# A change to a kernel

A Trainium2 kernel in raw Bass for eight cores. Each change is traced through the code before it is run; then its result is given, and at the end why.

## The inputs

From the reference program:

~~~python
D_MODEL = 4096
BATCH = 4
SEQ = 2048
DEPTH = 1
DEC_BATCH = 128
DEC_SEQ = 4
PAST_LEN = 16384
PAGE_SIZE = 128
N_MEM = 256
D_POOL = 3 * D_MODEL // 8
D_CONV = 3 * D_MODEL // 8
D_XATTN = D_MODEL - D_POOL - D_CONV
N_XHEADS = 4
XHEAD_DIM = D_XATTN // N_XHEADS
POOL_WINDOWS = (2, 4, 8, 16)
N_POOL_GROUPS = len(POOL_WINDOWS)
POOL_GROUP = D_POOL // N_POOL_GROUPS
POOL_STATE = max(POOL_WINDOWS) - 1
CONV_WIDTH = 31
CONV_STATE = CONV_WIDTH - 1
D_IN = 2 * D_POOL + 3 * D_CONV + 2 * D_XATTN
EPS = 1e-6
kernel_name = "pool_conv_memory_hybrid_step"
def setup_inputs(seed: int = 0) -> dict:
    key = jax.random.key(seed)
    ks = jax.random.split(key, 24)
    f32 = jnp.float32
    nrm = lambda k, shape, scale: jax.random.normal(k, shape, f32) * scale
    return {
        "x_prompt": nrm(ks[0], (BATCH, SEQ, D_MODEL), 1.0),
        "mem_prompt": nrm(ks[1], (BATCH, N_MEM, D_MODEL), 1.0),
        "x_sample": nrm(ks[2], (DEC_BATCH, DEC_SEQ, D_MODEL), 1.0),
        "cache_mem_k": nrm(ks[3], (DEPTH, DEC_BATCH, N_MEM, N_XHEADS, XHEAD_DIM), 1.0),
        "cache_mem_v": nrm(ks[4], (DEPTH, DEC_BATCH, N_MEM, N_XHEADS, XHEAD_DIM), 1.0),
        "state_pool": nrm(ks[5], (DEPTH, DEC_BATCH, POOL_STATE, D_POOL), 1.0),
        "state_conv": nrm(ks[6], (DEPTH, DEC_BATCH, CONV_STATE, D_CONV), 0.5),
        "norm_g": 1.0 + nrm(ks[7], (DEPTH, D_MODEL), 0.02),
        "mem_norm_g": 1.0 + nrm(ks[8], (DEPTH, D_MODEL), 0.02),
        "w_in": nrm(ks[9], (DEPTH, D_MODEL, D_IN), D_MODEL ** -0.5),
        "w_mem_k": nrm(ks[10], (DEPTH, D_MODEL, D_XATTN), D_MODEL ** -0.5),
        "w_mem_v": nrm(ks[11], (DEPTH, D_MODEL, D_XATTN), D_MODEL ** -0.5),
        "w_pool": nrm(ks[12], (DEPTH, N_POOL_GROUPS, POOL_GROUP, POOL_GROUP), POOL_GROUP ** -0.5),
        "pool_scale": 1.0 + nrm(ks[13], (DEPTH, D_POOL), 0.02),
        "w_dw": nrm(ks[14], (DEPTH, CONV_WIDTH, D_CONV), CONV_WIDTH ** -0.5),
        "b_dw": nrm(ks[15], (DEPTH, D_CONV), 0.01),
        "conv_ln_g": 1.0 + nrm(ks[16], (DEPTH, D_CONV), 0.02),
        "conv_ln_b": nrm(ks[17], (DEPTH, D_CONV), 0.01),
        "w_pw": nrm(ks[18], (DEPTH, D_CONV, D_CONV), D_CONV ** -0.5),
        "w_out": nrm(ks[19], (DEPTH, D_MODEL, D_MODEL), D_MODEL ** -0.5),
        "final_norm_g": 1.0 + nrm(ks[20], (D_MODEL,), 0.02),
    }
~~~

## The kernel

This version passes the check below. Parts that the changes do not touch are left out, as marked.

~~~python
import contextlib
import collections
import numpy as np
import concourse.bass as bass
import concourse.mybir as mybir
from concourse.bass_utils import run_bass_kernel_spmd
F32 = mybir.dt.float32
BF16 = mybir.dt.bfloat16
AF = mybir.ActivationFunctionType
ALU = mybir.AluOpType
AX = mybir.AxisListType
ENGS = ("pe", "act", "dve", "pool", "sp")
NCORES = 8
D = 4096
NPR = 1024
NH = 32
NS = 64
NT = NPR + NH + NS
# ... lines 19 to 21 left out
C_G, C_MG, C_PSC, C_BDW, C_LNG, C_LNB, C_WDW, C_INV, C_END = 0, 32, 64, 76, 88, 100, 112, 484, 548
U_U, U_GA, U_V, U_GG, U_GB, U_Q, U_GC = 0, 12, 24, 36, 48, 60, 68
NSLOT = 6
# ... lines 25 to 39 left out
class Sched:
# ... lines 41 to 60 left out
    def _sem(self, key):
        if key not in self.sems:
            self.sems[key] = self.stack.enter_context(self.nc.semaphore("s%d" % self.nsem))
# ... lines 64 to 71 left out
    def deps(self, eng, r, w):
        need = {}
        def add(ev):
            key, val, src = ev
            if src == eng and eng == "pe":
                return
            if val > need.get(key, 0):
                need[key] = val
        for b in r:
            for ev in b.w:
                add(ev)
            if b.psum:
                for ev in b.r:
                    if ev[2] != eng:
                        add(ev)
        for b in w:
            for o in [b] + b.alias:
                for ev in o.w:
                    add(ev)
                for ev in o.r:
                    add(ev)
        for key, val in need.items():
            self._wait(eng, key, val)
# ... lines 95 to 102 left out
    def op(self, eng, fn, r=(), w=(), wa=(), t=0.0):
        self.deps(eng, r, tuple(w) + tuple(wa))
        key = ("eng", eng)
        sem = self._sem(key)
        self.cnt[key] += 1
        fn(self.h[eng]).then_inc(sem, 1)
        self._mark((key, self.cnt[key], eng), r, w, wa)
        self.t[eng] += t
    def dma(self, eng, fn, r=(), w=(), wa=(), sembuf=None):
        self.deps(eng, r, tuple(w) + tuple(wa))
        sb = sembuf or (w[0] if w else r[0])
        if sb.dsem is None:
            self.nbuf += 1
            sb.dsem = ("dma", sb.name, self.nbuf)
        sem = self._sem(sb.dsem)
        self.cnt[sb.dsem] += 16
        fn(self.h[eng]).then_inc(sem, 16)
        self._mark((sb.dsem, self.cnt[sb.dsem], "dma"), r, w, wa)
# ... lines 121 to 125 left out
def build_program(loads_rec=None):
# ... lines 127 to 131 left out
    x_d = din("x", [NT, D])
    mem_d = din("mem", [256, D])
# ... lines 134 to 137 left out
    cs_d = din("consts", [128, C_END])
    id_d = din("ident", [128, 128])
# ... lines 140 to 154 left out
    with contextlib.ExitStack() as st:
        S = Sched(nc, st)
        ntile = [0]
        def raw(name, off, shape, dt):
            ntile[0] += 1
            n = 1
            for s_ in shape:
                n *= s_
            size = n * (4 if dt is F32 else 2)
            assert off % 32 == 0 and BASE + off + size <= TOP, (name, off, size, TOP - BASE)
            return nc.alloc_sbuf_tensor_at("%s_%d" % (name, ntile[0]), [128] + list(shape), dt, offset=BASE + off), size
        def at(name, off, shape, dt):
            t, size = raw(name, off, shape, dt)
            return t, S.buf(name, [(off, off + size)])
        HTS = 32 * NT * 2
        HT, _ = raw("HT", 0, [32, NT], BF16)
        HTb = [S.buf("HT%d" % i, [(kc * NT * 2 + i * 256, kc * NT * 2 + min(NT, i * 128 + 128) * 2) for kc in range(32)])
# ... lines 172 to 174 left out
        slots = [at("slot", o + 4096 * i, [2048], BF16) for i in range(NSLOT)]
        o += 4096 * NSLOT
        CS, CSb = at("CS", o, [C_END], F32)
        o += 2208
        IDB, IDb = at("IDB", o, [128], BF16)
        o += 256
        ONES, ONb = at("ONES", o, [128], BF16)
        o += 256
        NST, _ = raw("NST", o, [36], F32)
        NSTb = [S.buf("NST%d" % i) for i in range(11)]
        o += 160
        R = o
        R_SS = R + 26112
        R_YB = R + 34816
        R_AT = R + 73984
        R_Q = R + 87040
        R_EA = R + 99200
        R_HI = R + 107904
        R_LO = R + 110080
        R_END = R + 112000
        CCA = [at("CCA", R + 2176 * j, [W], BF16) for j in range(12)]
        SS, SSb = at("SS", R_SS, [W], F32)
        QS, _ = raw("QS", R_SS + 4352, [W], F32)
# ... lines 198 to 201 left out
        def y_tile(j, p):
            oo = R_YB + 4352 * p
            return (raw("YB", oo, [W], F32)[0],
                    [S.buf("YB%d_0" % j, [(oo, oo + 2048)]), S.buf("YB%d_1" % j, [(oo + 2048, oo + 4096)]),
                     S.buf("YB%d_2" % j, [(oo + 4096, oo + 4352)])])
        for j in range(12):
            t, tb = y_tile(j, j % 9)
            YB.append(t)
            YBb.append(tb)
        YF3 = [y_tile(j, 9 + j) for j in range(3)]
        EU, _ = raw("EU", R_AT, [EUW], F32)
        EUp = S.buf("EUp", [(R_AT, R_AT + 4224)])
        EUs = S.buf("EUs", [(R_AT + 4224, R_AT + 5440)])
        TW = [at("TW", R_AT + 5440 * (1 + i), [EUW], F32) for i in range(2)]
        SGt, SGtb = at("SGt", R_AT + 5440 * 2, [W], F32)
        PL = [at("PL", R_AT + 16320 + 2176 * i, [W], BF16) for i in range(3)]
        WP, WPb = at("WP", R_AT + 22848, [3, 384], BF16)
        T16, T16b = at("T16", R_AT + 25152, [16], F32)
        EA, EAb = [], []
        for i in range(2):
            EA.append(raw("EA", R_EA + 4224 * i, [NH + NPR], F32)[0])
            EAb.append([S.buf("EA%d" % i, [(R_EA + 4224 * i, R_EA + 4224 * i + 4224)])])
        ESA, ESAb = at("ESA", R_EA + 8448, [16, 34], F32)
        SQ, SQb = at("SQ", R_EA + 10624, [544], F32)
        SGS = [at("SGS", R_END + 1024 + 256 * i, [NS], F32) for i in range(2)]
        HM, _ = raw("HM", R_YB + 5 * 4352, [32, 256], BF16)
# ... lines 228 to 239 stand in the diff
        QC, _ = raw("QC", q_off[7], [1, W], BF16)
        Qt = [QA[:, c, :] for c in range(5)] + [QB[:, 0, :], QB[:, 1, :], QC[:, 0, :]]
        Qb = [[S.buf("Q%d_%d" % (c, i), [(q_off[c] + 256 * i, q_off[c] + min(2176, 256 * i + 256))]) for i in range(9)] for c in range(8)]
        MU, MUb = at("MU", R_EA, [W], F32)
        RS, RSb = at("RS", R_EA + 4352, [W], F32)
        HI, HIb = at("HI", R_HI, [W], BF16)
        LO, LOb = at("LO", R_LO, [W], BF16)
        LNX = [at("LNX", R_SS + 2176 * POS[j], [W], BF16) for j in range(12)]
        CCB = [at("CCB", R + 52224 + 2176 * j, [W], BF16) for j in range(12)]
        c_off = [R + 80512] + q_off[0:7]
        CCC = [at("CCC", c_off[c], [W], BF16) for c in range(8)]
        SGB, SGBb = at("SGB", R + 82688, [W], F32)
        KT, KTb = at("KT", R_EA, [8, 256], BF16)
        PB, PBb = at("PB", R_EA + 4096, [4, 256], BF16)
        OS, OSb = at("OS", R_EA + 6144, [8, NS], F32)
        SM = [at("SM", R_EA + 8192 + 64 * i, [16], F32) for i in range(4)]
        PTS, PTSb = at("PTS", R + 97920, [8, NS], BF16)
# ... lines 257 to 262 left out
        YT = [at("YT", R + 82688 + 2048 * i, [512], F32) for i in range(2)]
        YT += [at("YT", 65536 + 2048 * i, [512], F32) for i in range(2)]
        JK, JKb = at("JK", 65536 + 4096, [512], BF16)
        SSQ, _ = raw("SSQ", 65536 + 5120, [9, 8], F32)
# ... lines 267 to 270 left out
        FG, FGb = at("FG", slot_o, [D], F32)
        PZ = [st.enter_context(nc.psum_tensor("pz%d" % i, [128, 1024], F32)) for i in range(3)]
        PS = [st.enter_context(nc.psum_tensor("ps%d" % i, [128, 512], F32)) for i in range(2)]
        PZ16 = [t.bitcast(BF16) for t in PZ]
        PS16 = [t.bitcast(BF16) for t in PS]
        PZb = [S.buf("pz%d" % i, [(i * 4096, i * 4096 + 4096)], True) for i in range(3)]
        PSb = [S.buf("ps%d" % i, [(12288 + i * 2048, 14336 + i * 2048)], True) for i in range(2)]
        PO = [(PZ[i // 2][:, (i % 2) * 512:(i % 2) * 512 + 512], S.buf("po%d" % i, [(i * 2048, i * 2048 + 2048)], True))
              for i in range(6)]
        PO += [(PS[i][:, :], S.buf("po%d" % (6 + i), [(12288 + i * 2048, 14336 + i * 2048)], True)) for i in range(2)]
        rot = {"pz": 0, "ps": 0}
        def pz():
            i = rot["pz"] % 3
            rot["pz"] += 1
            return i
        def ps():
            i = rot["ps"] % 2
            rot["ps"] += 1
            return i
# ... lines 290 to 302 stand in the diff
                s = free_slots.popleft()
                load_slot[k] = s
                n = 1536 if name == "pw" else 2048
                S.dma("pool", lambda e: e.dma_start(out=slots[s][0][:, 0:n], in_=LD[name][i]), w=[slots[s][1]])
        def w_get(name, i):
            k = wst["get"]
            wst["get"] += 1
            if recording:
                rec.append((name, i))
                return k % NSLOT
            assert loads[k] == (name, i) and k in load_slot, (k, loads[k], name, i)
            return load_slot[k]
# ... lines 315 to 321 stand in the diff
        def mm(out, lhsT, rhs, start, stop, r, w):
            n = 1
            for s_ in rhs.shape[1:]:
                n *= s_
            S.op("pe", lambda e: e.matmul(out, lhsT=lhsT, rhs=rhs, start=start, stop=stop), r=r, w=w, t=max(64, n) / 2400 + 0.0025)
        def sync_est(eng):
            S.t[eng] = max(S.t[eng], S.t["pe"])
        def act(out, in_, func, r, w, n, wa=(), **kw):
            S.op("act", lambda e: e.activation(out=out, in_=in_, func=func, **kw), r=r, w=w, wa=wa, t=n / 1200 + 0.25)
        def acopy(out, in_, r, w, n, wa=()):
            S.op("act", lambda e: e.copy(out=out, in_=in_), r=r, w=w, wa=wa, t=n / 1200 + 0.2)
        def tt(out, a, b, op, r, w, n, wa=()):
            S.op("dve", lambda e: e.tensor_tensor(out=out, in0=a, in1=b, op=op), r=r, w=w, wa=wa, t=n / 960 + 0.13)
        def ts(out, a, s1, s2, op0, op1, r, w, n, wa=()):
            if s2 is None:
                S.op("dve", lambda e: e.tensor_scalar(out=out, in0=a, scalar1=s1, scalar2=None, op0=op0), r=r, w=w, wa=wa, t=n / 960 + 0.13)
            else:
                S.op("dve", lambda e: e.tensor_scalar(out=out, in0=a, scalar1=s1, scalar2=s2, op0=op0, op1=op1), r=r, w=w, wa=wa,
                     t=n / 960 + 0.13)
        def stt(out, a, s, b, op0, op1, r, w, n, wa=()):
            S.op("dve", lambda e: e.scalar_tensor_tensor(out=out, in0=a, scalar=s, in1=b, op0=op0, op1=op1), r=r, w=w, wa=wa,
                 t=n / 960 + 0.13)
        bg = collections.deque()
        done = set()
        def bg_run(until):
            while bg and S.t["dve"] < until:
                try:
                    next(bg[0][1])
                except StopIteration:
                    done.add(bg[0][0])
                    bg.popleft()
        def bg_need(name):
            while bg and name not in done:
                try:
                    next(bg[0][1])
# ... lines 357 to 372 stand in the diff
                 r=[nb], w=[nb])
            S.op("dve", lambda e: e.reciprocal(out=NST[0:rows, 24 + i:25 + i], in_=NST[0:rows, 12 + i:13 + i]), r=[nb], w=[nb])
            S.op("act", lambda e: e.activation(out=xn[0:rows, 0:2048], in_=xt[0:rows, 0:2048], func=AF.Copy, scale=NST[0:rows, 24 + i:25 + i]),
# ... lines 376 to 385 stand in the diff
                    k = pz()
                    t16, tb = PZ16[k], PZb[k]
# ... lines 388 to 395 stand in the diff
                    r=[tb, CSb], wa=[dstb], t=1.2)
        SEGB = [HTb[0:4], HTb[4:8], HTb[8:9]]
        def seg_ops(sl, half, seg, lo, zi, si, rhsb):
            view = slots[sl][0][:, :].rearrange("p (k n) -> p k n", k=16)
            for k in range(16):
                kc = half * 16 + k
                for sg in seg:
                    if sg < 2:
                        out, a, b, tb = PZ[zi][:, sg * 512:(sg + 1) * 512], sg * 512, sg * 512 + 512, PZb[zi]
                    else:
                        out, a, b, tb = PS[si][:, 0:NT - lo], lo, NT, PSb[si]
                    mm(out, view[:, k, :], HT[:, kc, a:b], kc == 0, kc == 31, [slots[sl][1]] + SEGB[sg], [tb])
        def unit(idx, lo):
            zi, si = pz(), ps()
            for half in range(2):
                sl = w_get("in", 2 * idx + half)
                seg_ops(sl, half, (0, 1, 2), lo, zi, si, None)
                w_release(sl)
            bg_run(S.t["pe"] - 2.0)
            sync_est("dve")
# ... lines 416 to 434 stand in the diff
            wc = C_WDW + j * 31
            tmp = SQ[:, 0:496].rearrange("p (s k) -> p s k", s=16)
            ys = YB[j][:, NPR:W].rearrange("p (s r) -> p s r", s=16)
            for t_ in range(4):
                tt(tmp, ESA[:, :, t_:t_ + 31], CS[:, wc:wc + 31][:, None, :].broadcast_to([128, 16, 31]), ALU.mult, [ESAb, CSb], [SQb], 496)
                S.op("dve", lambda e, t_=t_: e.tensor_reduce(out=ys[:, :, t_:t_ + 1], in_=tmp, axis=AX.X, op=ALU.add),
                     r=[SQb], w=[YBb[j][2]], t=0.65)
            ts(ys, ys, col(C_BDW + j), None, ALU.add, None, [YBb[j][2], CSb], [YBb[j][2]], NS)
# ... lines 443 to 448 stand in the diff
        def sq_add(j, h):
            a, b = h * 544, h * 544 + 544
            if j == 0:
                S.op("dve", lambda e: e.tensor_copy(out=QS[:, a:b], in_=SQ[:]), r=[SQb], w=[QSb[h]], t=0.6)
            else:
                tt(QS[:, a:b], QS[:, a:b], SQ[:], ALU.add, [SQb, QSb[h]], [QSb[h]], 544)
        def conv_gen(j):
            b = j % 2
            wc = C_WDW + j * 31
            for k in range(31):
                for h in range(2):
                    o_ = YB[j][:, h * 512:(h + 1) * 512]
                    i_ = EA[b][:, 2 + k + h * 512:2 + k + h * 512 + 512]
                    if k == 0:
                        ts(o_, i_, col(wc), col(C_BDW + j), ALU.mult, ALU.add, [EAb[b][0], CSb], [YBb[j][h]], 400)
                    else:
                        stt(o_, i_, col(wc + k), o_, ALU.mult, ALU.add, [EAb[b][0], CSb, YBb[j][h]], [YBb[j][h]], 512)
# ... lines 466 to 475 left out
            if j < 3:
                S.dma("sp", lambda e: e.dma_start(out=y_d[128 * j:128 * j + 128, 0:W], in_=YB[j][:]), r=YBb[j], w=[spb[j]])
            yield
        spb = [S.buf("sp%d" % j) for j in range(3)]
        def eus_load(j):
            S.dma("sp", lambda e: e.dma_start(out=EU[:, NH + NPR:], in_=spin_d[j]), w=[EUs])
        def u_evac(j, zi, si):
            g = j // 3
            wdt = POOLW[g]
            es = EU[:, NH + NPR:].rearrange("p (s r) -> p s r", s=16)
            acopy(EU[:, 0:NH], PS[si][:, 0:NH], [PSb[si]], [EUp], NH)
            acopy(es[:, :, 15:19], PS[si][:, NH:NH + NS].rearrange("p (s r) -> p s r", s=16), [PSb[si]], [], NS, wa=[EUs])
            acopy(EU[:, NH:NH + NPR], PZ[zi][:, :], [PZb[zi]], [], NPR, wa=[EUp])
            S.dma("sp", lambda e: e.dma_start(out=pss_d[j], in_=EU[:, NH + NPR:]), r=[EUs])
            S.dma("sp", lambda e: e.dma_start(out=psp_d[j], in_=EU[:, NH + NPR - 15:NH + NPR]), r=[EUp])
            sync_est("dve")
            S.t["dve"] += 1.0
            src, srcb = EU, [EUp, EUs]
            for l in range(1, g + 2):
                off = 1 << (l - 1)
                lo = (1 << l) - 1
                d_, db_ = TW[l % 2]
                tt(d_[:, lo:EUW], src[:, lo:EUW], src[:, lo - off:EUW - off], ALU.add, srcb, [db_], EUW)
                src, srcb = d_, [db_]
            pl, plb = PL[j % 3]
            stt(pl[:, 0:NPR], src[:, NH:NH + NPR], 1.0 / wdt, EU[:, NH:NH + NPR], ALU.mult, ALU.subtract, srcb + [EUp], [plb], NPR)
            ic = C_INV + g * 16
            tt(T16[:], src[:, NH:NH + 16], CS[:, ic:ic + 16], ALU.mult, srcb + [CSb], [T16b], 16)
            tt(pl[:, 0:16], T16[:], EU[:, NH:NH + 16], ALU.subtract, [T16b, EUp], [plb], 16)
            stt(pl[:, NPR:W].rearrange("p (s r) -> p s r", s=16), src[:, NH + NPR:].rearrange("p (s r) -> p s r", s=16)[:, :, 15:19],
                1.0 / wdt, es[:, :, 15:19], ALU.mult, ALU.subtract, srcb + [EUs], [plb], NS)
            if j < 11:
                eus_load(j + 1)
        def wp_load(g):
            S.dma("pool", lambda e: e.dma_start(out=WP[:].rearrange("p a b -> p (a b)"), in_=w_pool_d[g]), w=[WPb])
        def ga_evac(j, zi, si):
            act(SGt[:, NPR:W], PS[si][:, 0:NS], AF.Silu, [PSb[si]], [SGtb], NS)
            act(SGt[:, 0:NPR], PZ[zi][:, :], AF.Silu, [PZb[zi]], [], NPR, wa=[SGtb])
        def mix(j):
            g, dj = j // 3, j % 3
            z, s = pz(), ps()
            for cc in range(3):
                for sg, (a, b) in enumerate(((0, 512), (512, 1024), (1024, W))):
                    out, tb = (PZ[z][:, a:b], PZb[z]) if sg < 2 else (PS[s][:, 0:NS], PSb[s])
                    mm(out, WP[:, cc, dj * 128:(dj + 1) * 128], PL[cc][0][:, a:b], cc == 0, cc == 2, [WPb, PL[cc][1]], [tb])
            sync_est("dve")
            stt(CCA[j][0][:, NPR:W], PS[s][:, 0:NS], col(C_PSC + j), SGt[:, NPR:W], ALU.mult, ALU.mult, [PSb[s], SGtb, CSb], [CCA[j][1]], NS)
            stt(CCA[j][0][:, 0:NPR], PZ[z][:, :], col(C_PSC + j), SGt[:, 0:NPR], ALU.mult, ALU.mult, [PZb[z], SGtb, CSb], [CCA[j][1]], NPR)
# ... lines 524 to 526 left out
        def k_unit(c):
            z = pz()
            for half in range(2):
                sl = w_get("mk", 2 * c + half)
                view = slots[sl][0][:, :].rearrange("p (k n) -> p k n", k=16)
                for k in range(16):
                    kc = half * 16 + k
                    mm(PZ[z][:, 0:256], view[:, k, :], HM[:, kc, :], kc == 0, kc == 31, [slots[sl][1]] + HMb, [PZb[z]])
                w_release(sl)
            kst, kb = KST[nkst[0] % 2]
            nkst[0] += 1
            acopy(kst[:], PZ[z][:, 0:256], [PZb[z]], [kb], 256)
            S.dma("sp", lambda e: e.dma_start(out=mk_d[c], in_=kst[:]), r=[kb], wa=[mkb], sembuf=kb)
        def v_unit(v):
            z = pz()
            for q in range(4):
                sl = w_get("mv", 4 * v + q)
                view = slots[sl][0][:, :].rearrange("p (k n) -> p k n", k=8)
                for k in range(8):
                    kc = q * 8 + k
                    for m in range(2):
                        mm(PZ[z][:, m * 512:m * 512 + 256], HM[:, kc, m * 128:(m + 1) * 128], view[:, k, :], kc == 0, kc == 31,
                           [slots[sl][1], HMb[m]], [PZb[z]])
                w_release(sl)
            for m in range(2):
                kst, kb = KST[nkst[0] % 2]
                nkst[0] += 1
                acopy(kst[:], PZ[z][:, m * 512:m * 512 + 256], [PZb[z]], [kb], 256)
# ... lines 555 to 621 stand in the diff
        def flush_mix():
            while pend:
                mix(pend.pop(0))
        def run_unit(kind, i):
            if TRACE:
                print("%8.1f dve %8.1f bg %d  %s %d" % (S.t["pe"], S.t["dve"], len(bg), kind, i))
            if kind == "u":
                flush_mix()
                u_evac(i, *unit(U_U + i, NPR))
            elif kind == "ga":
                z = unit(U_GA + i, NPR + NH)
                flush_mix()
                ga_evac(i, *z)
                pend.append(i)
            elif kind == "k":
                k_unit(i)
            elif kind == "v":
                v_unit(i)
            elif kind == "gg":
                gg_evac(i, *unit(U_GG + i, NPR))
                flush_mix()
            elif kind == "q":
                q_unit(i)
            elif kind == "vv":
                z = unit(U_V + i, NPR)
                flush_mix()
                v_evac(i, *z)
        def q_unit(c):
            zi, si = unit(U_Q + c, NPR + NH)
            acopy(Qt[c][:, NPR:W], PS[si][:, 0:NS], [PSb[si]], [Qb[c][8]], NS)
            acopy(Qt[c][:, 0:NPR], PZ[zi][:, :], [PZb[zi]], Qb[c][0:8], NPR)
        def pair(j):
            run_unit("gg", j)
            run_unit("vv", j)
        def idle(j):
            return j < 2 or "conv%d" % (j - 2) in done
        def stats():
            zz = []
            for src, sbs in ((SS, [SSb]), (QS, QSb)):
                z, s = pz(), ps()
                zz.append((z, s))
                acopy(HI[:], src[:], sbs, [HIb], W)
                tt(LO[:], src[:], HI[:], ALU.subtract, sbs + [HIb], [LOb], W)
                for part, pb in ((HI, HIb), (LO, LOb)):
                    for sg, (a, b) in enumerate(((0, 512), (512, 1024), (1024, W))):
                        out, tb = (PZ[z][:, a:b], PZb[z]) if sg < 2 else (PS[s][:, 0:NS], PSb[s])
                        mm(out, ONES[:], part[:, a:b], part is HI, part is LO, [ONb, pb], [tb])
            (z, s), (z2, s2) = zz
            ts(MU[:, NPR:W], PS[s][:, 0:NS], 1.0 / 1536, None, ALU.mult, None, [PSb[s]], [MUb], NS)
            ts(MU[:, 0:NPR], PZ[z][:, :], 1.0 / 1536, None, ALU.mult, None, [PZb[z]], [], NPR, wa=[MUb])
            tt(RS[:], MU[:], MU[:], ALU.mult, [MUb], [RSb], W)
            stt(RS[:, NPR:W], PS[s2][:, 0:NS], 1.0 / 1536, RS[:, NPR:W], ALU.mult, ALU.subtract, [PSb[s2], RSb], [RSb], NS)
            stt(RS[:, 0:NPR], PZ[z2][:, :], 1.0 / 1536, RS[:, 0:NPR], ALU.mult, ALU.subtract, [PZb[z2], RSb], [RSb], NPR)
        def ln_gen(js, first):
            if first:
                act(RS[:], RS[:], AF.Sqrt, [RSb], [RSb], W, scale=1.0, bias=EPS)
                S.op("dve", lambda e: e.reciprocal(out=RS[:], in_=RS[:]), r=[RSb], w=[RSb], t=7.0)
                yield
            for j in js:
                y, yb = YF3[j] if j < 3 else (YB[j], YBb[j])
                tt(y[:], y[:], MU[:], ALU.subtract, yb + [MUb], yb, W)
# ... lines 683 to 692 stand in the diff
            if ready is None and "conv11" in done:
                ready = S.t["dve"] + 8
            if ready is not None and S.t["pe"] >= ready:
                ready = 1e9
                stats()
                bg.append(("ln0", ln_gen((9, 10, 11, 3, 4, 5, 6, 7, 8), True)))
                if back:
                    bg.append(("ln1", ln_gen((0, 1, 2), False)))
# ... lines 701 to 703 left out
            elif kl:
                for _ in range(2):
                    if kl:
                        run_unit(*kl.popleft())
                if al:
                    run_unit(*al.popleft())
            elif al:
                run_unit(*al.popleft())
            else:
                if not back:
                    back = True
                    flush_mix()
                    for i in range(3):
                        S.dma("sp", lambda e, i=i: e.dma_start(out=YF3[i][0][:], in_=y_d[128 * i:128 * i + 128, 0:W]), r=[spb[i]], w=YF3[i][1])
                    if ready == 1e9:
                        bg.append(("ln1", ln_gen((0, 1, 2), False)))
# ... lines 720 to 724 left out
                run_unit("q", ql.popleft())
        assert ready == 1e9
        bg_need("ln1")
        S.dma("pool", lambda e: e.dma_start(out=KT[:], in_=mk_d.rearrange("c p m -> p c m")), r=[mkb], w=[KTb])
        def softmax(z, k):
            sm, smb = SM[k % 4]
            tv = PZ[z][:, :].rearrange("p (h n) -> p h n", h=4)
            S.op("dve", lambda e: e.tensor_reduce(out=sm[:, 0:4], in_=tv, axis=AX.X, op=ALU.max), r=[PZb[z]], w=[smb], t=1.2)
            ts(sm[:, 4:8], sm[:, 0:4], -1.0 / 16, None, ALU.mult, None, [smb], [smb], 4)
            for h in range(4):
                act(tv[:, h, :], tv[:, h, :], AF.Exp, [PZb[z], smb], [], 256, wa=[PZb[z], smb], scale=1.0 / 16, bias=sm[:, 4 + h:5 + h],
                    accum_out=sm[:, 8 + h:9 + h])
            S.op("dve", lambda e: e.reciprocal(out=sm[:, 12:16], in_=sm[:, 8:12]), r=[smb], w=[smb], t=0.1)
            tt(PB[:], tv, sm[:, 12:16][:, :, None].broadcast_to([128, 4, 256]), ALU.mult, [PZb[z], smb], [PBb], 1024)
        def p_transpose():
            z = pz()
            tv = PZ16[z][:, 0:1024].rearrange("p (k n) -> p k n", k=8)
            for h in range(4):
                for mc in range(2):
                    S.op("pe", lambda e, h=h, mc=mc: e.transpose(out=tv[:, 2 * h + mc, :], in_=PB[:, h, mc * 128:(mc + 1) * 128],
                                                                 identity=IDB[:]), r=[PBb, IDb], w=[PZb[z]], t=0.06)
            return tv, PZb[z]
        def qk_prompt(ti):
            z = pz()
            for h in range(4):
                for ec in range(2):
                    c = 2 * h + ec
                    mm(PZ[z][:, h * 256:(h + 1) * 256], Qt[c][:, ti * 128:(ti + 1) * 128], KT[:, c, :], ec == 0, ec == 1,
                       [Qb[c][ti], KTb], [PZb[z]])
            softmax(z, ti)
        def tr_prompt(ti):
            tv, tb = p_transpose()
            a, b = ti * 128, ti * 128 + 128
            acopy(QA[:, :, a:b], tv[:, 0:5, :], [tb], [Qb[c][ti] for c in range(5)], 640)
            acopy(QB[:, :, a:b], tv[:, 5:7, :], [tb], [Qb[c][ti] for c in (5, 6)], 256)
            acopy(QC[:, :, a:b], tv[:, 7:8, :], [tb], [Qb[7][ti]], 128)
        def qk_sample(q):
            z = pz()
            for jj in range(4):
                s_ = 4 * q + jj
                w0 = NPR + (4 * s_ if s_ < 8 else 4 * s_ - 28)
                sl = w_get("ck", s_)
                view = slots[sl][0][:, :].rearrange("p (c m) -> p c m", c=8)
# ... lines 768 to 774 left out
        def tr_sample(q):
            tv, tb = p_transpose()
# ... lines 777 to 781 left out
        def pv_sample(q):
            z = pz()
            for jj in range(4):
                s_ = 4 * q + jj
                sl = w_get("cv", s_)
                view = slots[sl][0][:, :].rearrange("p (m e) -> p m e", m=2)
# ... lines 788 to 794 left out
        for j in range(12):
            zi, si = unit(U_GB + j, NPR + NH)
# ... lines 797 to 800 left out
            sl = w_get("pw", j)
            view = slots[sl][0][:, 0:1536].rearrange("p (k n) -> p k n", k=12)
            z, s = pz(), ps()
            for kc in range(12):
                for sg, (a, b) in enumerate(((0, 512), (512, 1024), (1024, W))):
                    out, tb = (PZ[z][:, a:b], PZb[z]) if sg < 2 else (PS[s][:, 0:NS], PSb[s])
# ... lines 807 to 816 left out
        def wo_load():
# ... lines 818 to 820 left out
            t, tb = wo_free.popleft()
# ... lines 822 to 837 left out
        for c in range(8):
            b = c % 2
            zi, si = unit(U_GC + c, NPR + NH)
# ... lines 841 to 852 left out
        OT = [(128 * i, 128 * i, 128) for i in range(8)] + [(NPR, NPR + NH, NS)]
# ... lines 854 to 857 left out
        def xr_load():
# ... lines 859 to 863 left out
            t0, x0, rows = OT[ti]
# ... lines 865 to 868 left out
        def yf_load():
# ... lines 870 to 874 left out
            t0, x0, rows = OT[ti]
            S.dma("sp", lambda e: e.dma_start(out=YF[m % 6][0][0:rows, :], in_=y_d[t0:t0 + rows, p * 1024:(p + 1) * 1024]),
                  r=[ydb[ti]], w=[YF[m % 6][1]])
        for n, (blk, ti) in enumerate(order):
            t0, x0, rows = OT[ti]
# ... lines 880 to 887 left out
            for q in range(4):
                t, tb = wo_list[4 * blk + q]
                for k in range(8):
                    kc = 8 * q + k
# ... lines 892 to 898 left out
            if not last:
                S.dma("sp", lambda e: e.dma_start(out=y_d[t0:t0 + rows, blk * 512:(blk + 1) * 512], in_=yt[0:rows, :]),
                      r=[yb], wa=[ydb[ti]], sembuf=yb)
# ... lines 902 to 906 left out
            else:
# ... lines 908 to 914 left out
                def put(src, sb_, c0, c1):
                    S.dma("sp", lambda e: e.dma_start(out=y_d[t0:t0 + rows, c0:c1], in_=src[0:rows, 0:c1 - c0]), r=[sb_], sembuf=sb_)
# ... lines 917 to 933 left out
def _host_inputs(inp):
# ... lines 935 to 940 left out
    sp = np.zeros((128, 1536, 19), np.float32)
# ... lines 942 to 965 left out
    for c in range(NCORES):
        b, half = c // 2, c % 2
# ... lines 968 to 986 left out
def kernel(**inputs):
# ... lines 988 to 993 left out
    R = res.results
# ... lines 995 to 1002 left out
    for c in range(NCORES):
        b, half = c // 2, c % 2
# ... lines 1005 to 1017 left out
~~~

## The check

Each version is built for the chip and then run in the instruction-level simulator with its race detector on. The run must end, and the outputs must be finite and agree with the reference within bounds. A version can fail by a data race, a semaphore race, a deadlock, NaN or inf, wrong values, a read of memory that it has not written, or a refusal by the build. The simulator fills memory that was never written with NaN and refuses most reads of bytes that still belong to an earlier tile.

## Change 1, to the kernel above

~~~diff
--- before.py
+++ after.py
@@ -228,12 +228,13 @@
         HMb = [S.buf("HM%d" % i, [(R_YB + 5 * 4352 + kc * 512 + i * 256, R_YB + 5 * 4352 + kc * 512 + i * 256 + 256)
                                   for kc in range(32)]) for i in range(2)]
         KST = [at("KST", R_END, [256], F32), at("KST", R_YB + 5 * 4352 + 16384, [256], F32)]
-        XT = [at("XT", R, [D], F32), at("XT", R + 16384, [D], F32)]
+        XT = [at("XT", R, [D], F32), at("XT", R + 16384, [D], F32), at("XT", R_YB + 5 * 4352, [D], F32)]
         XN, XNb = [], []
-        for i, oo in enumerate((R_YB + 4352, R_YB + 3 * 4352)):
+        for i, oo in enumerate((R_YB + 4352, R_YB + 3 * 4352, R_AT + 5440)):
             XN.append(raw("XN", oo, [D], BF16)[0])
             XNb.append([S.buf("XN%d_%d" % (i, h), [(oo + 4096 * h, oo + 4096 * h + 4096)]) for h in range(2)])
         IDF, IDFb = at("IDF", R_AT, [128], F32)
+        slots += [at("slot", R_AT + 13632 + 4096 * i, [2048], BF16) for i in range(2)]
         q_off = [R_Q + 2176 * c for c in range(5)] + [R_HI, R_LO, R + 78336]
         QA, _ = raw("QA", q_off[0], [5, W], BF16)
         QB, _ = raw("QB", q_off[5], [2, W], BF16)
@@ -290,13 +291,13 @@
         recording = loads_rec is None
         rec = []
         loads = loads_rec or []
-        wst = {"issue": 0, "get": 0}
-        free_slots = collections.deque(range(NSLOT))
+        wst = {"issue": 0, "get": 0, "limit": 0}
+        free_slots = collections.deque((0, 1, 2, 3, NSLOT, NSLOT + 1, 4, 5))
         load_slot = {}
         def w_fill():
             if recording:
                 return
-            while free_slots and wst["issue"] < len(loads):
+            while free_slots and wst["issue"] < min(len(loads), wst["limit"]):
                 k = wst["issue"]
                 wst["issue"] += 1
                 name, i = loads[k]
@@ -315,7 +316,8 @@
         def w_release(s):
             if recording:
                 return
-            free_slots.append(s)
+            if s < NSLOT:
+                free_slots.append(s)
             w_fill()
         def col(c):
             return CS[:, c:c + 1]
@@ -357,16 +359,17 @@
                 except StopIteration:
                     done.add(bg[0][0])
                     bg.popleft()
-        S.dma("sp", lambda e: e.dma_start(out=CS[:], in_=cs_d), w=[CSb])
-        S.dma("sp", lambda e: e.dma_start(out=IDF[:], in_=id_d), w=[IDFb])
-        S.op("dve", lambda e: e.tensor_copy(out=IDB[:], in_=IDF[:]), r=[IDFb], w=[IDb])
         S.op("dve", lambda e: e.memset(ONES[:], 1.0), w=[ONb])
-        def norm_load(i, src, rows):
-            b = i % 2
-            S.dma("sp", lambda e: e.dma_start(out=XT[b][0][0:rows, :], in_=src), w=[XT[b][1]])
-        def norm_scale(i, rows):
-            b = i % 2
-            xt, xtb, xn, xnb, nb = XT[b][0], XT[b][1], XN[b], XNb[b], NSTb[i]
+        ORD = (8, 0, 1, 2, 3, 4, 5, 6, 7, 9, 10)
+        TILES = [(x_d[128 * i:min(NT, 128 * i + 128), :], min(NT - 128 * i, 128)) for i in range(9)]
+        TILES += [(mem_d[0:128, :], 128), (mem_d[128:256, :], 128)]
+        def norm_load(n):
+            if n < 11:
+                src, rows = TILES[ORD[n]]
+                S.dma("sp", lambda e: e.dma_start(out=XT[n % 3][0][0:rows, :], in_=src), w=[XT[n % 3][1]])
+        def norm_scale(n):
+            i, rows = ORD[n], TILES[ORD[n]][1]
+            xt, xtb, xn, xnb, nb = XT[n % 3][0], XT[n % 3][1], XN[n % 3], XNb[n % 3], NSTb[i]
             S.op("act", lambda e: e.activation(out=xn[0:rows, :], in_=xt[0:rows, :], func=AF.Square, accum_out=NST[0:rows, i:i + 1]),
                  r=[xtb], w=[xnb[0], xnb[1], nb])
             S.op("act", lambda e: e.activation(out=NST[0:rows, 12 + i:13 + i], in_=NST[0:rows, i:i + 1], func=AF.Sqrt, scale=1.0 / D, bias=EPS),
@@ -376,10 +379,16 @@
                  r=[xtb, nb], w=[xnb[0]])
             S.op("dve", lambda e: e.tensor_scalar(out=xn[0:rows, 2048:4096], in0=xt[0:rows, 2048:4096], scalar1=NST[0:rows, 24 + i:25 + i],
                                                   scalar2=None, op0=ALU.mult), r=[xtb, nb], w=[xnb[1]], t=2.2)
-        def norm_transpose(i, rows, gcol, dst, dstb, c0, small):
-            b = i % 2
-            for q in range(4):
-                if small:
+            norm_load(n + 3)
+        def norm_transpose(n, qs):
+            i, rows = ORD[n], TILES[ORD[n]][1]
+            xn, xnb = XN[n % 3], XNb[n % 3]
+            if i < 9:
+                gcol, dst, dstb, c0 = C_G, HT, HTb[i], 128 * i
+            else:
+                gcol, dst, dstb, c0 = C_MG, HM, HMb[i - 9], (i - 9) * 128
+            for q in qs:
+                if i < 9:
                     k = ps()
                     t16, tb = PS16[k], PSb[k]
                 else:
@@ -388,8 +397,8 @@
                 tv = t16[:, 0:1024].rearrange("p (k n) -> p k n", k=8)
                 for k in range(8):
                     kc = q * 8 + k
-                    S.op("pe", lambda e, k=k, kc=kc, tv=tv: e.transpose(out=tv[:, k, 0:rows], in_=XN[b][0:rows, kc * 128:(kc + 1) * 128],
-                                                                        identity=IDB[0:rows, 0:rows]), r=[XNb[b][q // 2], IDb], w=[tb], t=0.06)
+                    S.op("pe", lambda e, k=k, kc=kc, tv=tv: e.transpose(out=tv[:, k, 0:rows], in_=xn[0:rows, kc * 128:(kc + 1) * 128],
+                                                                        identity=IDB[0:rows, 0:rows]), r=[xnb[q // 2], IDb], w=[tb], t=0.06)
                 S.op("dve", lambda e, q=q, tv=tv: e.tensor_tensor(
                     out=dst[:, q * 8:(q + 1) * 8, c0:c0 + rows], in0=tv[:, :, 0:rows],
                     in1=CS[:, gcol + q * 8:gcol + q * 8 + 8][:, :, None].broadcast_to([128, 8, rows]), op=ALU.mult),
@@ -416,19 +425,27 @@
             return zi, si
         def esa_load(j):
             S.dma("sp", lambda e: e.dma_start(out=ESA[:].rearrange("p s r -> p (s r)"), in_=scin_d[j]), w=[ESAb])
+        def gg_small(j, si):
+            b = j % 2
+            act(EA[b][:, 0:NH], PS[si][:, 0:NH], AF.Sigmoid, [PSb[si]], [EAb[b][0]], NH)
+            act(SGS[b][0][:], PS[si][:, NH:NH + NS], AF.Sigmoid, [PSb[si]], [SGS[b][1]], NS)
+        def gg_main(j, zi):
+            b = j % 2
+            act(EA[b][:, NH:NH + NPR], PZ[zi][:, :], AF.Sigmoid, [PZb[zi]], [], NPR, wa=[EAb[b][0]])
         def gg_evac(j, zi, si):
-            b = j % 2
             if j >= 2:
                 bg_need("conv%d" % (j - 2))
-            act(EA[b][:, 0:NH], PS[si][:, 0:NH], AF.Sigmoid, [PSb[si]], [EAb[b][0]], NH)
-            act(SGS[b][0][:], PS[si][:, NH:NH + NS], AF.Sigmoid, [PSb[si]], [SGS[b][1]], NS)
-            act(EA[b][:, NH:NH + NPR], PZ[zi][:, :], AF.Sigmoid, [PZb[zi]], [], NPR, wa=[EAb[b][0]])
-        def v_evac(j, zi, si):
+            gg_small(j, si)
+            gg_main(j, zi)
+        def v_small(j, si):
             b = j % 2
             ea = EAb[b][0]
             tt(EA[b][:, 0:NH], PS[si][:, 0:NH], EA[b][:, 0:NH], ALU.mult, [PSb[si], ea], [], NH, wa=[ea])
             tt(ESA[:, :, 30:34], PS[si][:, NH:NH + NS].rearrange("p (s r) -> p s r", s=16),
                SGS[b][0][:].rearrange("p (s r) -> p s r", s=16), ALU.mult, [PSb[si], SGS[b][1]], [ESAb], NS)
+        def v_main(j, zi):
+            b = j % 2
+            ea = EAb[b][0]
             tt(EA[b][:, NH:], PZ[zi][:, :], EA[b][:, NH:], ALU.mult, [PZb[zi], ea], [], NPR, wa=[ea])
             S.dma("sp", lambda e: e.dma_start(out=css_d[j], in_=ESA[:].rearrange("p s r -> p (s r)")), r=[ESAb])
             S.dma("sp", lambda e: e.dma_start(out=csp_d[j], in_=EA[b][:, NH + NPR - 30:NH + NPR]), r=[ea])
@@ -443,6 +460,9 @@
             if j < 11:
                 esa_load(j + 1)
             bg.append(("conv%d" % j, conv_gen(j)))
+        def v_evac(j, zi, si):
+            v_small(j, si)
+            v_main(j, zi)
         def sq_half(j, h):
             a, b = h * 544, h * 544 + 544
             act(SQ[:], YB[j][:, a:b], AF.Square, YBb[j], [SQb], 544)
@@ -555,67 +575,89 @@
                 S.dma("sp", lambda e, m=m, kst=kst: e.dma_start(out=mv_d[m * 128:(m + 1) * 128, v * 256:(v + 1) * 256], in_=kst[:]),
                       r=[kb], wa=[mvb], sembuf=kb)
         mkb, mvb = S.buf("mk"), S.buf("mv")
-        TILES = [(x_d[128 * i:min(NT, 128 * i + 128), :], min(NT - 128 * i, 128)) for i in range(9)]
-        TILES += [(mem_d[0:128, :], 128), (mem_d[128:256, :], 128)]
-        nload = [0]
-        def stage_load():
-            i = nload[0]
-            nload[0] += 1
-            if i < 11:
-                norm_load(i, *TILES[i])
-        def tile_T(i):
-            norm_scale(i, TILES[i][1])
-            stage_load()
-            if i == 0 and not recording:
-                S.deps("pool", [XT[0][1]], [])
-                w_fill()
-            if i < 9:
-                norm_transpose(i, TILES[i][1], C_G, HT, HTb[i], 128 * i, True)
+        def w_gate(n, upto):
+            S.deps("pool", [XT[n % 3][1]], [])
+            wst["limit"] = upto
+            w_fill()
+        norm_load(0)
+        S.dma("sp", lambda e: e.dma_start(out=CS[:], in_=cs_d), w=[CSb])
+        S.dma("sp", lambda e: e.dma_start(out=IDF[:], in_=id_d), w=[IDFb])
+        S.op("dve", lambda e: e.tensor_copy(out=IDB[:], in_=IDF[:]), r=[IDFb], w=[IDb])
+        S.deps("sp", [CSb], [])
+        norm_load(1)
+        S.deps("sp", [XT[0][1]], [])
+        norm_load(2)
+        FIRST = (U_GG, U_V, U_GG + 1)
+        fs = {}
+        rot["pz"] = 3
+        def piece(u, a, b):
+            if u not in fs:
+                fs[u] = [w_get("in", 2 * FIRST[u] + h) for h in range(2)]
+            if b == NT:
+                k = ps()
+                out, tb = PS[k][:, 0:NT - a], PSb[k]
             else:
-                norm_transpose(i, 128, C_MG, HM, HMb[i - 9], (i - 9) * 128, False)
-        stage_load()
-        stage_load()
+                k = None
+                out, tb = PZ[u][:, a:b], PZb[u]
+            for kc in range(32):
+                sl = fs[u][kc // 16]
+                view = slots[sl][0][:, :].rearrange("p (k n) -> p k n", k=16)
+                mm(out, view[:, kc % 16, :], HT[:, kc, a:b], kc == 0, kc == 31, [slots[sl][1]] + HTb[a // 128:(b + 127) // 128], [tb])
+            return k
+        def whole(n):
+            norm_scale(n)
+            norm_transpose(n, range(4))
+        whole(0)
+        esa_load(0)
+        whole(1)
+        w_gate(2, 2)
+        whole(2)
+        norm_scale(3)
+        norm_transpose(3, (0, 1))
+        w_gate(4, 4)
+        piece(0, 0, 256)
+        norm_transpose(3, (2, 3))
+        gg_small(0, piece(0, NPR, NT))
+        norm_scale(4)
+        norm_transpose(4, range(4))
+        piece(0, 256, 512)
+        w_gate(6, 6)
+        piece(1, 0, 256)
+        piece(1, 256, 512)
+        v_small(0, piece(1, NPR, NT))
+        whole(5)
+        whole(6)
+        piece(0, 512, 768)
+        piece(1, 512, 768)
+        w_gate(8, 8)
+        gg_small(1, piece(2, NPR, NT))
+        piece(2, 0, 256)
+        norm_scale(7)
+        norm_transpose(7, (0, 1))
+        piece(2, 256, 512)
+        norm_transpose(7, (2, 3))
+        piece(2, 512, 768)
+        norm_scale(8)
+        norm_transpose(8, (0, 1))
+        piece(0, 768, 896)
+        norm_transpose(8, (2, 3))
+        piece(1, 768, 896)
+        piece(2, 768, 896)
+        wst["limit"] = 1 << 30
+        for u in range(3):
+            piece(u, 896, 1024)
+            for sl in fs[u]:
+                w_release(sl)
+            if u == 0:
+                gg_main(0, 0)
+            elif u == 1:
+                v_main(0, 1)
+            else:
+                gg_main(1, 2)
         wp_load(0)
-        esa_load(0)
-        first = [("in", 2 * u + h) for u in (U_GG, U_V, U_U) for h in range(2)]
-        z3 = [0, 1, 2]
-        rot["pz"] = 3
-        fs = []
-        def first_seg(u, seg, lo, zi, si):
-            for half in range(2):
-                seg_ops(fs[2 * u + half], half, (seg,), lo, zi, si, None)
-        for i in range(4):
-            tile_T(i)
-        fs += [w_get(*f) for f in first]
-        first_seg(0, 0, NPR, 0, 0)
-        tile_T(4)
-        first_seg(1, 0, NPR, 1, 1)
-        tile_T(5)
-        first_seg(2, 0, NPR, 2, 0)
-        tile_T(6)
-        tile_T(7)
-        first_seg(0, 1, NPR, 0, 0)
-        tile_T(8)
         eus_load(0)
-        first_seg(1, 1, NPR, 1, 1)
-        first_seg(2, 1, NPR, 2, 0)
-        first_seg(0, 2, NPR, 0, 0)
-        for s_ in fs[0:2]:
-            w_release(s_)
-        gg_evac(0, 0, 0)
-        first_seg(1, 2, NPR, 1, 1)
-        for s_ in fs[2:4]:
-            w_release(s_)
-        sync_est("dve")
-        v_evac(0, 1, 1)
-        first_seg(2, 2, NPR, 2, 0)
-        for s_ in fs[4:6]:
-            w_release(s_)
-        u_evac(0, 2, 0)
-        rot["ps"] = 1
-        tile_T(9)
-        tile_T(10)
-        S.t["dve"] = S.t["pe"]
+        S.op("dve", lambda e: e.memset(ONES[:], 1.0), w=[ONb])
+        S.t["dve"] = S.t["pe"] + 7.0
         a_units = [(k, 3 * g + i) for g in range(4) for k in ("u", "ga") for i in range(3)]
         kv_units = [("k", c) for c in range(8)] + [("v", v) for v in range(4)]
         pend = []
@@ -683,10 +725,14 @@
                 tt(y[:], y[:], RS[:], ALU.mult, yb + [RSb], yb, W)
                 act(LNX[j][0][:], y[:], AF.Silu, yb + [CSb], [LNX[j][1]], W, scale=col(C_LNG + j), bias=col(C_LNB + j))
                 yield
-        al = collections.deque(a_units[1:])
+        run_unit("vv", 1)
+        for n in (9, 10):
+            norm_scale(n)
+            norm_transpose(n, range(4))
+        al = collections.deque(a_units)
         kl = collections.deque(kv_units)
         ql = collections.deque(range(8))
-        j = 1
+        j = 2
         ready = None
         back = False
         while j < 12 or al or kl or ql:
~~~

### Trace

**Step 1. The diff in order.**
- XT gains a third 16384-byte buffer at `R_YB + 5 * 4352`. XN gains a third at `R_AT + 5440`. Two extra weight slots, 6 and 7, sit at `R_AT + 13632`.
- `wst` gains `limit`. The free list becomes 0,1,2,3,6,7,4,5. Slots 6 and 7 are not recycled.
- `norm_load`, `norm_scale` and `norm_transpose` go by position n, with `ORD` and n % 3. Tile 8 comes first, the mem tiles 9 and 10 last.
- `gg_evac` and `v_evac` are split into small and main parts.
- The start-up is rewritten with `w_gate`, `piece` and `whole`. The third early unit is `U_GG + 1` in place of `U_U`.
- `run_unit("vv", 1)` now precedes tiles 9 and 10. `al` keeps all its units, and j starts at 2.

**Step 2. Addresses, relative to R.** R_YB = 34816, R_AT = 73984.
- XT0 is 0..16384, XT1 16384..32768, XT2 56576..72960 (the same bytes as HM).
- XN0 is 39168..47360, XN1 47872..56064, XN2 79424..87616.
- Slots 6 and 7 are 87616..91712 and 91712..95808.

XN2 ends exactly where slot 6 starts. IDF ends at 74496, below XN2. All the offsets are multiples of 32, and the new regions end below `R_END`, where KST already starts, so the assertion in `raw` holds. The new regions are registered through `S.buf` with ranges, and `deps` walks `[b] + b.alias` for each write. The body of `S.buf` is left out, so its alias lists are not visible.

**Step 3. Do the weight gates meet every `w_get`?** The limit is 2 at `w_gate(2, 2)`, so loads 0 and 1 go to slots 0 and 1. `w_gate(4, 4)` sends loads 2 and 3 to slots 2 and 3, before `piece(0, 0, 256)` gets loads 0 and 1. `w_gate(6, 6)` sends loads 4 and 5 to slots 6 and 7, just before piece(1) gets 2 and 3. `w_gate(8, 8)` sends loads 6 and 7 to slots 4 and 5, before piece(2) gets 4 and 5. Then `unit(U_V + 1)` gets 6 and 7. Each key is in `load_slot`, so the assertion holds. The gate's buffers also match: when `w_gate(8, 8)` runs, XT2 holds load 8, issued by `norm_scale(5)`. Slots 6 and 7 lie under SGt, TW[1] and PL, whose first writes come later, in `u_evac` and `ga_evac`, and those name the buffers in `w`.

**Step 4. Does each piece read finished HT columns?** Positions 0..8 hold tiles 8,0,1,2,3,4,5,6,7.
- First: `piece(0, 0, 256)` needs tiles 0 and 1, which are n = 1 and 2, both done.
- Middle: 512..768 needs tiles 4 and 5, which are n = 5 and 6, done.
- Last: 896..1024 needs tile 7, n = 8, whose second half precedes it.
- The tail NPR..NT needs tile 8, n = 0.

The slice `HTb[a // 128:(b + 127) // 128]` gives [8:9] for the tail, which is in range.

**Step 5. PSUM groups.** `piece(0, 0, 256)` and `piece(0, 256, 512)` share one bank of PZ[0], and each starts with `start` at kc = 0. The Trainium skill's PSUM page says such a matmul clears the written-bits of the whole bank but not the data. Is an open group hurt? Each piece finishes kc = 31 before the next opens, and a finished sum is not added to again. For u = 0, 1, 2 the banks are distinct. The tails use rotating PS banks, and the `w=[tb]` of the next user waits for `gg_small` or `v_small`. This closes.

**Step 6. Split evacuations.** `gg_small(0)` writes EA[0][:, 0:32] and SGS[0]. `v_small(0)` multiplies these and fills ESA, after `esa_load(0)`. `gg_main(0, 0)` then writes EA[0] from 32 on, and `v_main(0, 1)` multiplies it. `gg_small(1)` and `gg_main(1, 2)` go to EA[1]. `run_unit("vv", 1)` calls `v_evac`, which needs SGS[1], EA[1] and `esa_load(1)`, issued in `v_main(0)`. All are present.

**Step 7. The moved mem tiles.** The new order is `run_unit("vv", 1)`, then `for n in (9, 10): norm_scale(n)`. What has `v_main(1)` already written? Its body contains `ys = YB[j][:, NPR:W]`, four `tensor_reduce` writes into `ys`, and the bias add. YB[1] comes from `y_tile(1, 1)`, so its base is R_YB + 4352 = 39168. Columns 1024..1087 in fp32 are bytes 43264..43520.

`norm_scale(9)` uses `XN[n % 3]` = XN[0], at R_YB + 4352 = 39168 as well. Its second half, `xn[0:rows, 2048:4096]`, is bytes 43264..47360. The sample results of conv group 1 lie in its first 256 bytes.

Could some order save them? `norm_scale(9)` writes with `w=[xnb[0], xnb[1], nb]`, and the alias rule makes the Square wait for the earlier DVE writes. That orders the overwrite after `ys`. It prevents a race and does nothing to preserve the data.

Is `ys` computed again later? `conv_gen(1)` writes `YB[j][:, h * 512:(h + 1) * 512]` for h = 0, 1 only, which is columns 0..1023. The printed code has no second write of columns 1024..1087. In the removed code both mem tiles came before j = 1, with only conv 0 begun; YB[0] at 34816..39168 touches neither XN.

**Step 8. What the overwritten bytes become.** Rows are 128 for mem tile 9, so every partition is hit. The bytes end as bf16 normalized memory values, two per fp32 word. The upper one sets the float, so the words are finite and of order one. `sq_half(1, 1)` reads columns 544..1087, so the wrong squares enter QS. The printed `ln_gen` subtracts MU from `YB[1]` and feeds LNX[1]. For every sample row, 128 of the 1536 conv channels are then unrelated to the convolution, and the row's statistics are off too.

Does the read count as another tile's bytes? The kernel uses fixed overlapping addresses, and the bytes have been written; nothing printed gives raw tensors an owner.

**Step 9. Remaining places.** n = 10 uses XN1, 47872..56064, which is YB[3] and YB[4], not written yet. HM overlays XT2, last used by n = 8, and YB[5..8], also unused so far. The second `memset` of ONES repeats the same value. `pend` and `run_unit` are defined before `run_unit("vv", 1)`. `unit` takes PZ[0] from rot 3, after `gg_main(0, 0)` read it.

**Step 10. Weighing.** No stall, race or refusal was found in the printed lines. The loss in step 7 happens on every schedule, because the dependencies force it. It is finite and touches the decode rows strongly. The expected result is wrong values; the remaining doubt is how wide the bounds are and the left-out lines.

Verdict before the run: it gives wrong values (chance of passing: 6 in 100).

### Result

The version read memory that it had not written, or went out of bounds.

~~~text
RuntimeError: Attempt to read data for sbuf tensor YB_27_69 (id: 32) accessed memory that's potentially conflicting with
  - XN_62_104 (line 165, 
~~~

## Trying a fix

Step 7 found it. By the printed allocations `YB_27_69` is likely `YB[1]` and `XN_62_104` `XN[0]`, overlapping from 39168; the cut message gives no byte range. Position 9 needs an XN buffer holding no live YB data: `XN[1]`, then `XN[2]` for position 10.

~~~diff
--- before.py
+++ after.py
@@ -370,5 +370,6 @@
         def norm_scale(n):
             i, rows = ORD[n], TILES[ORD[n]][1]
-            xt, xtb, xn, xnb, nb = XT[n % 3][0], XT[n % 3][1], XN[n % 3], XNb[n % 3], NSTb[i]
+            m = (n + n // 9) % 3
+            xt, xtb, xn, xnb, nb = XT[n % 3][0], XT[n % 3][1], XN[m], XNb[m], NSTb[i]
             S.op("act", lambda e: e.activation(out=xn[0:rows, :], in_=xt[0:rows, :], func=AF.Square, accum_out=NST[0:rows, i:i + 1]),
                  r=[xtb], w=[xnb[0], xnb[1], nb])
@@ -383,5 +384,6 @@
         def norm_transpose(n, qs):
             i, rows = ORD[n], TILES[ORD[n]][1]
-            xn, xnb = XN[n % 3], XNb[n % 3]
+            m = (n + n // 9) % 3
+            xn, xnb = XN[m], XNb[m]
             if i < 9:
                 gcol, dst, dstb, c0 = C_G, HT, HTb[i], 128 * i
~~~

Positions 0 to 8 keep their buffers. Position 9 takes 47872..56064, under YB[3] and YB[4], which are still unwritten; position 10 takes 79424..87616, before `u_evac` writes TW. No space is added. XT[1] also overlaps SS and QS while it waits for position 10, but conv 0 has run only a few of its 62 steps by then. A second fault hidden in the new start-up or in left-out lines remains the main risk. Chance of passing: 84 in 100.

The patched version passed the check.

The pass bears out that `XN[0]` was the wrong buffer for position 9. Position 10 had `XN[1]` before, which held no live YB data either, and moves only because position 9 takes it. The pass does not settle which read was refused first (not run on a chip). The patch cures the fault and keeps both mem tiles after `run_unit("vv", 1)`. By the printed code, moving the loop over (9, 10) before that call should also do, at the cost of the new order (not run). "only a few of its 62 steps" rests partly on left-out lines of `conv_gen`.

## Why change 1 failed

The rule is the check's own: most reads of bytes that still belong to another tile are refused, and this one was. In the kernel before the change, `tile_T(9)` and `tile_T(10)` came before `pair(1)`, so no sample results of conv group 1 existed yet when XN was written.

A chip would be harmed: by the code, the sample results of channels 128..255 are lost on every order (not run).

The trace in hindsight. Step 7 reached the cause, with correct bytes. Step 8 went wrong in what it made of it: "nothing printed gives raw tensors an owner". Each raw tensor is a separate allocation through `nc.alloc_sbuf_tensor_at` with its own name, so the same bytes can belong to one tensor and later to another; here `XN[0]` wrote them last. Step 8 assumed that an overwritten byte counts simply as written, and followed the numbers to LNX[1] instead of stopping at the first read. Its path to LNX[1] is also misread: for j < 3 the printed `ln_gen` takes `YF3[j]`, the copy that the DMA at the end of `conv_gen` spills to `y_d` and that is loaded back later, and not `YB[1]`.

Step 10 inherited this and ranked finite wrong values first. The refused read necessarily precedes any comparison with the reference.

Step 9's finding that XN[1] lies on YB tiles not yet written stands, and the patched version uses it for position 9. The trace named no second fault, and the run of the patched version showed none.

To carry over. When a change moves a scratch write past the first partial write of a tensor at the same fixed address, compare the byte ranges and find which part is not rewritten. In this simulator most later reads of that part are refused before any wrong value can be compared.
